# A change to a kernel

A Trainium2 kernel in Tile. Each change is traced through the code before it is run; then its result is given, and at the end why.

## The inputs

From the reference program:

~~~python
D_MODEL = 1024
BATCH = 1
SEQ = 256
DEPTH = 2
GRID_W = 64
NORM_EPS = 1e-6
NA_HEADS = 8
NA_HEAD_DIM = 64
NA_WIDTH = NA_HEADS * NA_HEAD_DIM
NA_KH_MAX = 8
NA_KW = 16
SSD_D_INNER = D_MODEL
SSD_HEAD_DIM = 64
SSD_HEADS = SSD_D_INNER // SSD_HEAD_DIM
SSD_GROUPS = 4
SSD_STATE = 128
SSD_CONV = 4
SSD_CHUNK = 128
SSD_CONV_DIM = SSD_D_INNER + 2 * SSD_GROUPS * SSD_STATE
DT_MIN = 0.001
DT_MAX = 0.1
EVEN_SPLITS = [NA_WIDTH, 2 * NA_WIDTH, 3 * NA_WIDTH,
               3 * NA_WIDTH + SSD_D_INNER,
               3 * NA_WIDTH + SSD_D_INNER + SSD_CONV_DIM]
EVEN_IN_WIDTH = 3 * NA_WIDTH + SSD_D_INNER + SSD_CONV_DIM + 2 * SSD_HEADS
EVEN_MIX_WIDTH = NA_WIDTH + SSD_D_INNER
GQA_HEADS = 16
GQA_KV_HEADS = 4
GQA_HEAD_DIM = 64
GQA_Q_WIDTH = GQA_HEADS * GQA_HEAD_DIM
GQA_KV_WIDTH = GQA_KV_HEADS * GQA_HEAD_DIM
ODD_IN_WIDTH = GQA_Q_WIDTH + 2 * GQA_KV_WIDTH
ROPE_THETA = 10000.0
Q_BLOCK = 128
FFN_HIDDEN = -(-8 * D_MODEL // (3 * 256)) * 256
N_ODD = DEPTH // 2
def setup_inputs(seed=0):
    out = dict(first_inputs(seed))
    for name, value in second_inputs(seed + 1).items():
        if name != "x":
            out[name + "_2"] = value
    return out
def setup_inputs(seed=0):
    import zlib
    import numpy as np
    out = dict(_drawn_inputs(seed))
    spreads = {}
    factors = {'na_q_norm': 8.0,
     'na_k_norm': 8.0,
     'na_rel_bias': 8.0,
     'ssd_conv_b': 4.103,
     'ssd_D': 6.524,
     'ssd_out_norm': 3.158,
     'odd_mix_norm': 8.0,
     'gqa_q_norm': 8.0,
     'gqa_k_norm': 8.0,
     'ffn_norm': 2.9,
     'g_attn_grp_2': 21.872,
     'g_pool_grp_2': 22.448,
     'g_ple_2': 20.202,
     'g_mix_pre_2': 8.0,
     'pool_scale_2': 8.0,
     'g_mix_post_2': 8.0,
     'g_ffn_pre_2': 8.0,
     'g_ffn_post_2': 8.0}
    for name, (base, spread) in spreads.items():
        noise = np.random.default_rng([zlib.crc32(name.encode()), seed]).standard_normal(out[name].shape)
        drawn = base * np.exp(spread * noise) if base else spread * noise
        out[name] = __import__('jax').numpy.asarray(drawn.astype(out[name].dtype))
    for name, factor in factors.items():
        out[name] = (out[name] * factor).astype(out[name].dtype)
    return out
~~~

## The kernel

This version passes the check below. Parts that the changes do not touch are left out, as marked.

~~~python
import math
from contextlib import ExitStack
import concourse.bass as bass
import concourse.tile as tile
from concourse import mybir
from concourse._compat import with_exitstack
F32 = mybir.dt.float32
F32R = mybir.dt.float32r
I32 = mybir.dt.int32
AF = mybir.ActivationFunctionType
ALU = mybir.AluOpType
AX = mybir.AxisListType
PSUM = bass.MemoryType.PSUM
P = 128
D = 1024
T = 256
NT = 2
KD = 8
FF = 2816
FC = 11
FK = 22
EPS = 1e-6
NEG = -1.0e30
PV = {}
# ... lines 25 to 32 left out
NPV = _o
BV = {}
# ... lines 35 to 38 left out
NBV = _o
CV = {}
_o = 0
for _n, _w in (
    ("ident", 128), ("ones", 128), ("up", 128), ("lo", 128), ("sgt", 128), ("slt", 128),
    ("namask", 256), ("causal", 256), ("cos", 128), ("sin", 128),
):
    CV[_n] = (_o, _o + _w)
    _o += _w
NCV = _o
@with_exitstack
def model_kernel(ctx, tc, a, out, stop=None):
    nc = tc.nc
    vec, act, pe, gp = nc.vector, nc.scalar, nc.tensor, nc.gpsimd
    cpool = ctx.enter_context(tc.tile_pool(name="cpool", bufs=1))
    wraw = ctx.enter_context(tc.tile_pool(name="wraw", bufs=3))
    wsp = ctx.enter_context(tc.tile_pool(name="wsp", bufs=6))
    sm = ctx.enter_context(tc.tile_pool(name="sm", bufs=2))
    ps = ctx.enter_context(tc.tile_pool(name="ps", bufs=4, space=PSUM))
    x = [cpool.tile([P, D], F32, tag=f"x{t}", name=f"x{t}") for t in range(NT)]
    pv = cpool.tile([P, NPV], F32, tag="pv", name="pv")
    cst = cpool.tile([P, NCV], F32, tag="cst", name="cst")
    bv = cpool.tile([P, NBV], F32, tag="bv", name="bv")
    def pcol(name, i):
        o = PV[name][0] + i
        return pv[:, o:o + 1]
    def cc(name):
        return cst[:, CV[name][0]:CV[name][1]]
    def brow(name):
        return bv[:, BV[name][0]:BV[name][1]]
    ident = cc("ident")
    mhalf = cpool.tile([P, 16], F32, tag="mhalf", name="mhalf")
    gp.memset(mhalf, -0.5)
    def acc_tile(nm):
        return ps.tile([P, 512], F32, tag="acc", name=nm, bufs=4)
    def sc_tile(nm):
        return ps.tile([P, 512], F32, tag="sc", name=nm, bufs=2)
    def tp_tile(nm):
        return ps.tile([P, 512], F32, tag="tp", name=nm, bufs=2)
    def wload(src, k0, kn, nm, cols=512):
        raw = wraw.tile([P, 4, 512], F32, tag="raw", name=f"raw_{nm}_{k0}")
        nc.sync.dma_start(raw[:, 0:kn, 0:cols], src[:, k0:k0 + kn, :])
        res = []
        for i in range(0, kn, 2):
            n = min(2, kn - i)
            wh = wsp.tile([P, 2, 512], F32R, tag="wh", name=f"wh_{nm}_{k0 + i}")
            wl = wsp.tile([P, 2, 512], F32R, tag="wl", name=f"wl_{nm}_{k0 + i}")
            act.copy(wh[:, 0:n, 0:cols], raw[:, i:i + n, 0:cols])
            vec.tensor_tensor(out=wl[:, 0:n, 0:cols], in0=raw[:, i:i + n, 0:cols],
                              in1=wh[:, 0:n, 0:cols].bitcast(F32), op=ALU.subtract)
            for j in range(n):
                res.append((wh[:, j, 0:cols], wl[:, j, 0:cols]))
        return res
    def mm3(acc, x2, w2, start, stop):
        pe.matmul(acc, lhsT=x2[0], rhs=w2[0], start=start, stop=False)
        pe.matmul(acc, lhsT=x2[0], rhs=w2[1], start=False, stop=False)
        pe.matmul(acc, lhsT=x2[1], rhs=w2[0], start=False, stop=stop)
    def run(gen, n=None):
        while n is None or n > 0:
            try:
                next(gen)
            except StopIteration:
                return
            if n is not None:
                n -= 1
    def gemm(src, K, xf, done, nm, touter=0, kfirst=0, klast=None, accs=None, cols=512, pre=None):
        klast = K if klast is None else klast
        if accs is None:
            accs = [acc_tile(f"acc_{nm}_{t}") for t in range(NT)]
        pend = []
        for k0 in range(kfirst, klast, 4):
            kn = min(4, klast - k0)
            ws = pre if pre is not None and k0 == 0 else wload(src, k0, kn, nm, cols)
            for i in range(kn):
                k = k0 + i
                if klast == K and k >= K - touter:
                    pend.append((k, ws[i]))
                    continue
                for t in range(NT):
                    mm3(accs[t][:, 0:cols], xf(k, t), ws[i], k == 0, k == K - 1)
                if k == K - 1:
                    for t in range(NT):
                        done(t, accs[t])
                yield
        if pend:
            for t in range(NT):
                for k, w in pend:
                    mm3(accs[t][:, 0:cols], xf(k, t), w, k == 0, k == K - 1)
                done(t, accs[t])
                yield
    def gp_rms(ss_ap, n, width, nm):
        ms = sm.tile([P, n], F32, tag="gms", name=f"ms_{nm}", bufs=4)
        r = sm.tile([P, n], F32, tag="gr", name=f"r_{nm}", bufs=8)
        gp.tensor_scalar(out=ms, in0=ss_ap, scalar1=1.0 / width, scalar2=EPS, op0=ALU.mult, op1=ALU.add)
        gp.tensor_tensor(out=r, in0=ms, in1=mhalf[:, 0:n], op=ALU.pow)
        return r
    def sqsum(src, acc_ap, nm):
        j = sm.tile([P, 512], F32, tag="junk", name=f"junk_{nm}", bufs=1)
        act.activation(j[:, 0:src.shape[-1]], src, AF.Square, accum_out=acc_ap)
    def softplus(v, n, nm):
        nv = sm.tile([P, n], F32, tag="sp0", name=f"sp0_{nm}", bufs=1)
        e = sm.tile([P, n], F32, tag="sp1", name=f"sp1_{nm}", bufs=1)
        z = sm.tile([P, n], F32, tag="sp2", name=f"sp2_{nm}", bufs=1)
        q = sm.tile([P, n], F32, tag="sp3", name=f"sp3_{nm}", bufs=1)
        z2 = sm.tile([P, n], F32, tag="sp4", name=f"sp4_{nm}", bufs=1)
        vec.scalar_tensor_tensor(out=nv, in0=v, scalar=-1.0, in1=v, op0=ALU.mult, op1=ALU.min)
        act.activation(e, nv, AF.Exp)
        vec.tensor_scalar(out=z, in0=e, scalar1=2.0, scalar2=None, op0=ALU.add)
        vec.reciprocal(out=z, in_=z)
        vec.tensor_tensor(out=z, in0=z, in1=e, op=ALU.mult)
        vec.tensor_tensor(out=z2, in0=z, in1=z, op=ALU.mult)
        vec.tensor_scalar(out=q, in0=z2, scalar1=1.0 / 17.0, scalar2=None, op0=ALU.mult)
        for d in (15, 13, 11, 9, 7, 5, 3):
            vec.scalar_tensor_tensor(out=q, in0=q, scalar=1.0 / d, in1=z2, op0=ALU.add, op1=ALU.mult)
        vec.scalar_tensor_tensor(out=q, in0=q, scalar=1.0, in1=z, op0=ALU.add, op1=ALU.mult)
        vec.tensor_scalar(out=z2, in0=v, scalar1=0.0, scalar2=None, op0=ALU.max)
        vec.scalar_tensor_tensor(out=q, in0=q, scalar=2.0, in1=z2, op0=ALU.mult, op1=ALU.add)
        return q
    def split_T(src, t, dst, kbase, gname, g0, nm, n=4):
        tp = tp_tile(f"tp_{nm}")
        for j in range(n):
            pe.transpose(tp[:, j * P:(j + 1) * P], src[:, j * P:(j + 1) * P], ident)
        if gname is None:
            h = dst[0][:, t, kbase:kbase + n, :]
            l = dst[1][:, t, kbase:kbase + n, :]
            tv = tp[:, 0:n * P].rearrange("p (k c) -> p k c", k=n)
            act.copy(h, tv)
            vec.tensor_tensor(out=l, in0=tv, in1=h.bitcast(F32), op=ALU.subtract)
            return
        for j in range(n):
            tv = tp[:, j * P:(j + 1) * P]
            h = dst[0][:, t, kbase + j, :]
            l = dst[1][:, t, kbase + j, :]
            g = pcol(gname, g0 + j)
# ... lines 173 to 175 left out
    def xT_alloc(nm):
        return tuple(cpool.tile([P, NT, KD, P], F32R, tag=f"xT{s}", name=f"xT{s}_{nm}") for s in "hl")
    def xT_acc(xT):
        return lambda k, t: (xT[0][:, t, k, :], xT[1][:, t, k, :])
    class Prep:
        def __init__(self, gname, nm):
            self.g, self.nm = gname, nm
            self.xT = xT_alloc(nm)
            self.ss = [sm.tile([P, 2], F32, tag=f"ss{t}", name=f"ss{t}_{nm}") for t in range(NT)]
            self.r = [None, None]
            self.cnt = [0, 0]
        def half(self, n, t):
            xh = x[t][:, n * 512:(n + 1) * 512]
            split_T(xh, t, self.xT, 4 * n, self.g, 4 * n, f"{self.nm}_{n}_{t}")
            sqsum(xh, self.ss[t][:, n:n + 1], f"{self.nm}_{n}_{t}")
            self.cnt[t] += 1
            if self.cnt[t] == 2:
                s = sm.tile([P, 1], F32, tag="sst", name=f"sst_{self.nm}_{t}")
                gp.tensor_tensor(out=s, in0=self.ss[t][:, 0:1], in1=self.ss[t][:, 1:2], op=ALU.add)
                self.r[t] = gp_rms(s, 1, D, f"{self.nm}_{t}")
    def resid(n, t, acc):
        xh = x[t][:, n * 512:(n + 1) * 512]
        vec.tensor_tensor(out=xh, in0=acc, in1=xh, op=ALU.add)
    def ffn_up(pool, src, xT, r, nm, touter0=0):
        hT = []
        for c in range(FC):
            hh = pool.tile([P, NT, 2, P], F32R, tag=f"hh{c}", name=f"hh{c}_{nm}")
            hl = pool.tile([P, NT, 2, P], F32R, tag=f"hl{c}", name=f"hl{c}_{nm}")
            hT.append((hh, hl))
        rh, rc = [], []
        for t in range(NT):
            u = sm.tile([P, 1], F32, tag="rh", name=f"rh_{nm}_{t}", bufs=4)
            v = sm.tile([P, 1], F32, tag="rc", name=f"rc_{nm}_{t}", bufs=4)
            gp.tensor_scalar(out=u, in0=r[t], scalar1=0.5, scalar2=None, op0=ALU.mult)
            gp.tensor_tensor(out=v, in0=u, in1=r[t], op=ALU.mult)
            rh.append(u)
            rc.append(v)
        for c in range(FC):
            hids = [None, None]
            def done(t, acc, c=c, hids=hids):
                th = pool.tile([P, 256], F32, tag="th", name=f"th_{nm}_{c}_{t}", bufs=2)
                tg = pool.tile([P, 256], F32, tag="tg", name=f"tg_{nm}_{c}_{t}", bufs=2)
                hid = pool.tile([P, 256], F32, tag="hid", name=f"hid_{nm}_{c}_{t}", bufs=3)
                act.activation(th, acc[:, 0:256], AF.Tanh, scale=rh[t])
                vec.scalar_tensor_tensor(out=tg, in0=th, scalar=1.0, in1=acc[:, 0:256],
                                         op0=ALU.add, op1=ALU.mult)
                vec.scalar_tensor_tensor(out=hid, in0=acc[:, 256:512], scalar=rc[t], in1=tg,
                                         op0=ALU.mult, op1=ALU.mult)
                hids[t] = hid
                if t == 1:
                    tp = tp_tile(f"tph_{nm}_{c}")
                    tv = tp.rearrange("p (t k c) -> p t k c", t=2, k=2)
                    for tt in range(NT):
                        for j in range(2):
                            pe.transpose(tv[:, tt, j, :], hids[tt][:, j * P:(j + 1) * P], ident)
                    act.copy(hT[c][0], tv)
                    vec.tensor_tensor(out=hT[c][1], in0=tv, in1=hT[c][0].bitcast(F32), op=ALU.subtract)
            run(gemm(src[c], KD, xT_acc(xT), done, f"{nm}u{c}", touter=touter0 if c == 0 else 0))
        return lambda k, t: (hT[k // 2][0][:, t, k % 2, :], hT[k // 2][1][:, t, k % 2, :])
    def attn_unit(pool, nm, qk, nk, bias, vf, oap, after=None):
        KT = nk // P
        n = 2 * KT
        st = {}
        def scores():
            sc = sc_tile(f"sc_{nm}")
            sv = sc[:, 0:2 * nk].rearrange("p (h k) -> p h k", h=2)
            for h in range(2):
                qk(h, sv[:, h, :])
            p = pool.tile([P, 512], F32, tag="sp", name=f"p_{nm}", bufs=3)
            pvw = p[:, 0:2 * nk].rearrange("p (h k) -> p h k", h=2)
            src = sv
            if bias is not None:
                vec.tensor_tensor(out=pvw, in0=sv, in1=bias(), op=ALU.add)
                src = pvw
            mx = sm.tile([P, 2], F32, tag="mx", name=f"mx_{nm}", bufs=4)
            su = sm.tile([P, 2], F32, tag="su", name=f"su_{nm}", bufs=4)
            vec.tensor_reduce(out=mx, in_=src, axis=AX.X, op=ALU.max, negate=True)
            for h in range(2):
                act.activation(pvw[:, h, :], src[:, h, :], AF.Exp, bias=mx[:, h:h + 1],
                               accum_out=su[:, h:h + 1])
            vec.reciprocal(out=su, in_=su)
            st.update(p=p, su=su)
        def transposes():
            tp = tp_tile(f"pt_{nm}")
            for i in range(n):
                pe.transpose(tp[:, i * P:(i + 1) * P], st["p"][:, i * P:(i + 1) * P], ident)
            pT = pool.tile([P, 512], F32, tag="pT", name=f"pT_{nm}", bufs=2)
            act.copy(pT[:, 0:n * P], tp[:, 0:n * P])
            st["pT"] = pT
        def values():
            o = tp_tile(f"o_{nm}")
            ov = o[:, 0:128].rearrange("p (h d) -> p h d", h=2)
            for h in range(2):
                for kt in range(KT):
                    i = h * KT + kt
                    pe.matmul(ov[:, h, :], lhsT=st["pT"][:, i * P:(i + 1) * P], rhs=vf(h, kt),
                              start=kt == 0, stop=kt == KT - 1)
            vec.tensor_tensor(out=oap, in0=ov, in1=st["su"].unsqueeze(2).to_broadcast([P, 2, 64]), op=ALU.mult)
            if after is not None:
                after()
        return scores, transposes, values
    def pipeline(units, dist):
        for slot in range(len(units) + dist[-1]):
            for j, d in enumerate(dist):
                if 0 <= slot - d < len(units):
                    units[slot - d][j]()
            yield
    def weave(main, other, plan):
        for n in plan:
            run(main, 1)
            run(other, n)
        run(main)
        run(other)
    with ExitStack() as ph:
        E = ph.enter_context(tc.tile_pool(name="E", bufs=1))
        h0 = cpool.tile([P, KD, T], F32R, tag="xTh", name="h0")
        l0 = cpool.tile([P, KD, T], F32R, tag="xTl", name="l0")
        nc.sync.dma_start(pv, a["pvec"])
        warm = sm.tile([P, 1], F32, tag="warm", name="warm", bufs=1)
        act.activation(warm, mhalf[:, 0:1], AF.Exp)
        xts = [E.tile([P, 4, T], F32, tag="xs", name=f"xt{i}", bufs=2) for i in range(2)]
        ws_q = []
        for i in range(4):
            nc.sync.dma_start(xts[i // 2][:, 2 * (i % 2):2 * (i % 2) + 2], a["xT"][:, 2 * i:2 * i + 2])
            if i < 2:
                ws_q += wload(a["w_qkz"][0], 2 * i, 2, "e0")
            for k in (2 * i, 2 * i + 1):
                xt = xts[k // 4][:, k % 4, :]
                g = pcol("g_even", k)
                vec.tensor_scalar(out=h0[:, k, :], in0=xt, scalar1=g, scalar2=None, op0=ALU.mult)
                vec.scalar_tensor_tensor(out=l0[:, k, :], in0=xt, scalar=g,
                                         in1=h0[:, k, :].bitcast(F32), op0=ALU.mult, op1=ALU.subtract)
        def x0(k, t):
            return (h0[:, k, t * P:(t + 1) * P], l0[:, k, t * P:(t + 1) * P])
        for t in range(NT):
            nc.sync.dma_start(x[t], a["x"][t])
        nc.sync.dma_start(cst, a["consts"])
        nc.sync.dma_start(bv, a["bvec"].partition_broadcast(P))
        ss = sm.tile([P, 2], F32, tag="ss0", name="ss_in")
        rbc = E.tile([P, T], F32, tag="rbc", name="rbc")
        rps = sc_tile("rps")
        r0, rh0 = [], []
        for t in range(NT):
            j = E.tile([P, D], F32, tag="cb3", name=f"xj{t}", bufs=3)
            act.activation(j, x[t], AF.Square, accum_out=ss[:, t:t + 1])
            r = gp_rms(ss[:, t:t + 1], 1, D, f"in{t}")
            r0.append(r)
            u = sm.tile([P, 1], F32, tag="rh0", name=f"rh0_{t}")
            gp.tensor_scalar(out=u, in0=r, scalar1=0.5, scalar2=None, op0=ALU.mult)
            rh0.append(u)
            dg = E.tile([P, P], F32, tag="cy", name=f"dg{t}", bufs=2)
            vec.tensor_scalar(out=dg, in0=ident, scalar1=r, scalar2=None, op0=ALU.mult)
            pe.matmul(rps[:, t * P:(t + 1) * P], lhsT=cc("ones"), rhs=dg, start=True, stop=True)
        act.copy(rbc, rps[:, 0:T])
        cw = sm.tile([P, 64], F32, tag="cw", name="cw", bufs=1)
        cb = sm.tile([P, 16], F32, tag="cb", name="cb", bufs=1)
        gp.tensor_scalar(out=cw, in0=pv[:, PV["conv_w"][0]:PV["conv_w"][1]], scalar1=0.5, scalar2=None, op0=ALU.mult)
        gp.tensor_scalar(out=cb, in0=pv[:, PV["conv_b"][0]:PV["conv_b"][1]], scalar1=0.5, scalar2=None, op0=ALU.mult)
        xpads = []
        for i in range(3):
            xp = E.tile([P, 260], F32, tag=f"xp{i}", name=f"xp{i}")
            gp.memset(xp[:, 0:2], 0.0)
            gp.memset(xp[:, 258:260], 0.0)
            xpads.append(xp)
        bc = [E.tile([P, 2, T], F32, tag="bc", name=f"bc{i}", bufs=4) for i in range(4)]
        xs = [E.tile([P, D], F32, tag="xs", name=f"xs{t}", bufs=2) for t in range(NT)]
        def xbc_chunk(c):
            accs = [acc_tile(f"xbc{c}_{j}") for j in range(4)]
            for k0 in range(0, KD, 4):
                ws = wload(a["w_xbc"][c], k0, 4, f"xbc{c}")
                for i in range(4):
                    k = k0 + i
                    wh, wl = ws[i]
                    for j in range(4):
                        cs = slice(j * P, (j + 1) * P)
                        d = accs[j][:, 0:T]
                        pe.matmul(d, lhsT=wh[:, cs], rhs=h0[:, k, :], start=k == 0, stop=False)
                        pe.matmul(d, lhsT=wh[:, cs], rhs=l0[:, k, :], start=False, stop=False)
                        pe.matmul(d, lhsT=wl[:, cs], rhs=h0[:, k, :], start=False, stop=k == KD - 1)
                    if k < KD - 1:
                        yield
            sT = []
            for j in range(4):
                ch = c * 4 + j
                xp = xpads[j % 3]
                vec.tensor_tensor(out=xp[:, 2:258], in0=accs[j][:, 0:T], in1=rbc, op=ALU.mult)
                y = E.tile([P, T], F32, tag="cy", name=f"cy{ch}", bufs=2)
                act.activation(y, xp[:, 0:T], AF.Identity, scale=cw[:, ch:ch + 1], bias=cb[:, ch:ch + 1])
                for k in range(1, 4):
                    vec.scalar_tensor_tensor(out=y, in0=xp[:, k:k + T], scalar=cw[:, k * 16 + ch:k * 16 + ch + 1],
                                             in1=y, op0=ALU.mult, op1=ALU.add)
                th = E.tile([P, T], F32, tag="cth", name=f"cth{ch}", bufs=2)
                act.activation(th, y, AF.Tanh)
                if c >= 2:
                    dst = bc[(c - 2) * 2 + j // 2][:, j % 2, :]
                else:
                    dst = E.tile([P, T], F32, tag="xsT", name=f"xsT{ch}", bufs=4)
                    sT.append(dst)
                vec.scalar_tensor_tensor(out=dst, in0=th, scalar=1.0, in1=y, op0=ALU.add, op1=ALU.mult)
            if c < 2:
                for t in range(NT):
                    tp = tp_tile(f"txs{c}_{t}")
                    for j in range(4):
                        pe.transpose(tp[:, j * P:(j + 1) * P], sT[j][:, t * P:(t + 1) * P], ident)
                    act.copy(xs[t][:, c * 512:(c + 1) * 512], tp)
            yield
        qkv = [[E.tile([P, 512], F32, tag="q2", name=f"qkv{c}_{t}", bufs=6) for t in range(NT)] for c in range(3)]
        def done_qk(c):
            def done(t, acc):
                s = qkv[c][t]
                act.activation(s, acc, AF.Copy, scale=r0[t])
                j = E.tile([P, 512], F32, tag="sp", name=f"qj{c}_{t}", bufs=3)
                act.activation(j, s, AF.Square)
                s8 = sm.tile([P, 8], F32, tag="s8", name=f"s8_{c}_{t}")
                vec.tensor_reduce(out=s8, in_=j.rearrange("p (h d) -> p h d", h=8), axis=AX.X, op=ALU.add)
                r8 = gp_rms(s8, 8, 64, f"qk{c}_{t}")
                sv = s.rearrange("p (h d) -> p h d", h=8)
                gp.tensor_tensor(out=sv, in0=sv, in1=r8.unsqueeze(2).to_broadcast([P, 8, 64]), op=ALU.mult)
            return done
        dv = sm.tile([P, NT, 2, 16], F32, tag="dv", name="dv", bufs=1)
        def done_v(i):
            def done(t, acc):
                act.activation(qkv[2][t][:, i * 256:(i + 1) * 256], acc[:, 0:256], AF.Copy, scale=r0[t])
                vec.scalar_tensor_tensor(out=dv[:, t, i, :], in0=acc[:, 256:272], scalar=r0[t],
                                         in1=brow("dt_bias")[:, i * 16:(i + 1) * 16], op0=ALU.mult, op1=ALU.add)
            return done
        qkT = []
        gq8 = sm.tile([P, 1], F32, tag="gq8", name="gq8", bufs=1)
        gp.tensor_scalar(out=gq8, in0=pcol("na_q", 0), scalar1=0.125, scalar2=None, op0=ALU.mult)
        def qk_T(c):
            halves = []
            for i in range(2):
                qt = E.tile([P, 2, T], F32, tag="y2", name=f"qkT{c}_{i}", bufs=4)
                tp = tp_tile(f"tqk{c}_{i}")
                tv = tp.rearrange("p (j t c) -> p j t c", j=2, t=2)
                for t in range(NT):
                    for j in range(2):
                        pe.transpose(tv[:, j, t, :], qkv[c][t][:, (2 * i + j) * P:(2 * i + j + 1) * P], ident)
                act.activation(qt, tp.rearrange("p (j s) -> p j s", j=2), AF.Copy,
                               scale=gq8 if c == 0 else pcol("na_k", 0))
                halves.append(qt)
            qkT.append(halves)
        run(gemm(a["w_qkz"][0], KD, x0, done_qk(0), "e0", pre=ws_q))
        run(xbc_chunk(2))
        run(gemm(a["w_qkz"][1], KD, x0, done_qk(1), "e1"))
        qk_T(0)
        run(xbc_chunk(3))
        run(gemm(a["w_vdt"][0], KD, x0, done_v(0), "ev0", cols=272))
        run(gemm(a["w_vdt"][1], KD, x0, done_v(1), "ev1", cols=272))
        qk_T(1)
        dtv = softplus(dv.rearrange("p t d h -> p (t d h)"), NT * 32, "dt").rearrange("p (t d h) -> p t d h", t=2, d=2)
        eA = sm.tile([P, 32], F32, tag="eA", name="eA", bufs=1)
        act.activation(eA, brow("A_log"), AF.Exp)
        av = sm.tile([P, NT, 2, 16], F32, tag="av", name="av", bufs=1)
# ... lines 430 to 435 left out
        eac = sm.tile([P, 4, 16], F32, tag="eac", name="eac", bufs=1)
        act.activation(eac, cps[:, 0:64].rearrange("p (i h) -> p i h", i=4), AF.Exp)
        ea = {1: eac[:, 0, :], 0: eac[:, 2, :]}
        wde = sm.tile([P, 2, 16], F32, tag="wde", name="wde", bufs=1)
        vec.tensor_tensor(out=wde[:, 0, :], in0=eac[:, 1, :], in1=dtv[:, 0, 0, :], op=ALU.mult)
        vec.tensor_tensor(out=wde[:, 1, :], in0=eac[:, 3, :], in1=dtv[:, 1, 1, :], op=ALU.mult)
        nao = [E.tile([P, 512], F32, tag=f"nao{t}", name=f"nao{t}") for t in range(NT)]
        mA = tuple(E.tile([P, NT, 4, P], F32R, tag=f"mA{s}", name=f"mA{s}") for s in "hl")
        def na_unit(t, pr):
            i, e = pr // 2, pr % 2
            def bias():
                b = E.tile([P, 2, T], F32, tag="am", name=f"nab{t}_{pr}", bufs=4)
                nc.sync.dma_start(b, a["na_bias"][t, pr])
                gp.tensor_tensor(out=b, in0=b, in1=cc("namask").unsqueeze(1).to_broadcast([P, 2, T]), op=ALU.add)
                return b
            def qk(h, acc):
                s = slice(e * 64, (e + 1) * 64)
                pe.matmul(acc, lhsT=qkT[0][i][s, h, t * P:(t + 1) * P], rhs=qkT[1][i][s, h, :], start=True, stop=True)
# ... lines 454 to 462 left out
        cbd = E.tile([P, NT, 4, P], F32, tag="cb3", name="cbd", bufs=3)
        cbo = E.tile([P, NT, 4, P], F32, tag="cb3", name="cbo", bufs=3)
        for s in range(NT):
            for gp2 in range(2):
# ... lines 467 to 471 left out
                gs = slice(2 * gp2, 2 * gp2 + 2)
                act.copy(cbd[:, s, gs, :], sv[:, :, s * P:(s + 1) * P])
                act.copy(cbo[:, s, gs, :], sv[:, :, (1 - s) * P:(2 - s) * P])
        ysb, ops, mB = {}, {}, []
        def ssd_unit(t, g):
# ... lines 477 to 482 left out
            def decays():
                sc = tp_tile(f"seg{t}_{g}")
                for d in range(2):
                    am = E.tile([P, 4, P], F32, tag="am", name=f"am{t}_{g}_{d}", bufs=4)
# ... lines 487 to 490 left out
                dw = E.tile([P, 4, P], F32, tag="q2", name=f"dw{t}_{g}", bufs=6)
# ... lines 492 to 497 left out
                m = E.tile([P, 4, P], F32, tag="sp", name=f"m{t}_{g}", bufs=3)
# ... lines 499 to 501 left out
                if gi == 0:
                    we = E.tile([P, 8, 64], F32, tag="q2", name=f"xe_{t}_{hf}", bufs=6)
                    gp.tensor_tensor(out=we, in0=xs[so][:, cs].rearrange("p (h d) -> p h d", h=8),
                                     in1=wde[:, so, hs].unsqueeze(2).to_broadcast([P, 8, 64]), op=ALU.mult)
                    xD = E.tile([P, 8, 64], F32, tag="bc", name=f"xD_{t}_{hf}", bufs=4)
# ... lines 507 to 510 left out
            def products():
# ... lines 512 to 522 left out
                if gi == 1:
                    y = E.tile([P, 8, 64], F32, tag="y2", name=f"y_{t}_{hf}", bufs=4)
# ... lines 525 to 532 left out
        def done_z(c):
            def done(t, acc):
                zh = E.tile([P, 512], F32, tag="bc", name=f"zh{c}_{t}", bufs=4)
                tz = E.tile([P, 512], F32, tag="pT", name=f"tz{c}_{t}", bufs=2)
                act.activation(zh, acc, AF.Copy, scale=rh0[t])
                act.activation(tz, acc, AF.Tanh, scale=rh0[t])
                vec.scalar_tensor_tensor(out=zh, in0=tz, scalar=1.0, in1=zh, op0=ALU.add, op1=ALU.mult)
                zg[t, c] = zh
                gate(t, c)
            return done
        def gate(t, c):
# ... lines 544 to 547 left out
            s2 = sm.tile([P, 2], F32, tag="s2", name=f"s2_{c}_{t}")
# ... lines 549 to 554 left out
            if len(mB) == c:
                mB.append((E.tile([P, NT, 4, P], F32R, tag="mBh0", name=f"mBh{c}") if c == 0 else
                           E.tile([P, NT, 4, P], F32R, tag="xs", name=f"mBh{c}", bufs=2),
                           E.tile([P, NT, 4, P], F32R, tag="cb3", name=f"mBl{c}", bufs=3)))
# ... lines 559 to 561 left out
        def zgen():
            for c in range(2):
                yield from gemm(a["w_qkz"][2 + c], KD, x0, done_z(c), f"z{c}")
        weave(ssd, zgen(), [2] * 8)
        mixs = [mA, mB[0], mB[1]]
        def mixf(k, t):
            m = mixs[k // 4]
            return (m[0][:, t, k % 4, :], m[1][:, t, k % 4, :])
# ... lines 570 to 573 left out
                def done(t, acc, n=n):
                    resid(n, t, acc)
                    prep.half(n, t)
                run(gemm(a["w_out_e"][n], 12, mixf, done, f"eo{n}", kfirst=k0, klast=k1, accs=accs[n]))
    def dump():
        for t in range(NT):
            nc.sync.dma_start(out[t], x[t])
    if stop == 1:
        return dump()
    def w2_plain(src, hf, gname, nm):
        prep = Prep(gname, nm)
        for n in range(2):
            def done(t, acc, n=n):
                resid(n, t, acc)
                prep.half(n, t)
            run(gemm(src[n], FK, hf, done, f"{nm}d{n}"))
        return prep
    with tc.tile_pool(name="F0", bufs=1) as F:
# ... lines 592 to 595 left out
    with tc.tile_pool(name="O", bufs=1) as O:
        tabs = {}
        for nm in ("gq", "gk"):
            g = brow(nm)
            if nm == "gq":
                gs = O.tile([P, 64], F32, tag="gs", name="gs")
                gp.tensor_scalar(out=gs, in0=g, scalar1=0.125, scalar2=None, op0=ALU.mult)
                g = gs
            C = O.tile([P, NT, 64], F32, tag=f"C{nm}", name=f"C{nm}")
            S = O.tile([P, NT, 64], F32, tag=f"S{nm}", name=f"S{nm}")
            gp.tensor_tensor(out=C, in0=cc("cos").rearrange("p (t d) -> p t d", t=2),
                             in1=g.unsqueeze(1).to_broadcast([P, NT, 64]), op=ALU.mult)
            sv = cc("sin").rearrange("p (t d) -> p t d", t=2)
            for t in range(NT):
                for e in range(2):
                    gp.tensor_tensor(out=S[:, t, e::2], in0=sv[:, t, e::2], in1=g[:, 1 - e::2], op=ALU.mult)
            tabs[nm] = (C, S)
        def rope(src, nh, t, tab, nm):
            C, S = tabs[tab]
            j = O.tile([P, 512], F32, tag="rj", name=f"rj_{nm}", bufs=1)
            jv = j[:, 0:nh * 64].rearrange("p (h d) -> p h d", h=nh)
            act.activation(jv, src, AF.Square)
            s8 = sm.tile([P, nh], F32, tag="s8", name=f"s8_{nm}")
            vec.tensor_reduce(out=s8, in_=jv, axis=AX.X, op=ALU.add)
            r8 = gp_rms(s8, nh, 64, nm)
            q = O.tile([P, 512], F32, tag="rq", name=f"rq_{nm}", bufs=2)
            qv = q[:, 0:nh * 64].rearrange("p (h d) -> p h d", h=nh)
            tm = O.tile([P, 512], F32, tag="rt", name=f"rt_{nm}", bufs=2)
            tv = tm[:, 0:nh * 64].rearrange("p (h d) -> p h d", h=nh)
            gp.tensor_tensor(out=qv, in0=src, in1=C[:, t, :].unsqueeze(1).to_broadcast([P, nh, 64]), op=ALU.mult)
            for e in range(2):
                vec.tensor_tensor(out=tv[:, :, e::2], in0=src[:, :, 1 - e::2],
                                  in1=S[:, t, e::2].unsqueeze(1).to_broadcast([P, nh, 32]), op=ALU.mult)
            vec.tensor_tensor(out=qv, in0=qv, in1=tv, op=ALU.add)
            return q, qv, r8.unsqueeze(2).to_broadcast([P, nh, 64])
        kT = O.tile([P, 4, T], F32, tag="kT", name="kT")
        vv = [None, None]
        rr = prep.r
        xf = xT_acc(prep.xT)
        def done_kv(t, acc):
            ks = O.tile([P, 512], F32, tag="q2", name=f"kv{t}", bufs=4)
            act.activation(ks, acc, AF.Copy, scale=rr[t])
            vv[t] = ks
            kd = O.tile([P, 4, 2, 64], F32, tag="kd", name=f"kd{t}", bufs=2)
            q, qv, r8 = rope(ks[:, 0:256].rearrange("p (h d) -> p h d", h=4), 4, t, "gk", f"k{t}")
            for e in range(2):
                vec.tensor_tensor(out=kd[:, :, e, :], in0=qv, in1=r8, op=ALU.mult)
            tp = tp_tile(f"tk{t}")
            for g in range(4):
                pe.transpose(tp[:, g * P:(g + 1) * P], kd[:, g, :, :].rearrange("p e d -> p (e d)"), ident)
            act.copy(kT[:, :, t * P:(t + 1) * P], tp.rearrange("p (g s) -> p g s", g=4))
        qT = [O.tile([P, NT, 4, P], F32, tag=f"qT{c}", name=f"qT{c}") for c in range(2)]
        def done_q(c):
            def done(t, acc):
                qs = O.tile([P, 512], F32, tag="q2", name=f"q{c}_{t}", bufs=4)
                act.activation(qs, acc, AF.Copy, scale=rr[t])
                q, qv, r8 = rope(qs.rearrange("p (h d) -> p h d", h=8), 8, t, "gq", f"q{c}_{t}")
                vec.tensor_tensor(out=qv, in0=qv, in1=r8, op=ALU.mult)
                tp = tp_tile(f"tq{c}_{t}")
                for j in range(4):
                    pe.transpose(tp[:, j * P:(j + 1) * P], q[:, j * P:(j + 1) * P], ident)
                act.copy(qT[c][:, t, :, :], tp.rearrange("p (j s) -> p j s", j=4))
            return done
        ot = [O.tile([P, D], F32, tag=f"ot{t}", name=f"ot{t}") for t in range(NT)]
        mo = tuple(O.tile([P, NT, KD, P], F32R, tag=f"mo{s}", name=f"mo{s}") for s in "hl")
        def ga_unit(c, t, pr):
            i, e = pr // 2, pr % 2
            def qk(h, acc):
                s = slice(e * 64, (e + 1) * 64)
                pe.matmul(acc, lhsT=qT[c][s, t, 2 * (i % 2) + h, :], rhs=kT[s, i, :], start=True, stop=True)
            return attn_unit(O, f"ga{t}_{pr}", qk, T, None,
                             lambda h, kt: vv[kt][:, 256 + i * 64:256 + (i + 1) * 64],
                             ot[t].rearrange("p (j e d) -> p j e d", e=2, d=64)[:, 2 * i:2 * i + 2, e, :],
                             after=(lambda: split_T(ot[t][:, c * 512:(c + 1) * 512], t, mo, 4 * c, None, 0,
                                                    f"ot{c}_{t}")) if pr % 4 == 3 else None)
        prep = Prep("g_ffn1", "f1")
        accs = [[acc_tile(f"oo{n}_{t}") for t in range(NT)] for n in range(2)]
        def ogen(k0):
            for n in range(2):
                def done(t, acc, n=n):
                    resid(n, t, acc)
                    prep.half(n, t)
                yield from gemm(a["w_out_o"][n], KD, xT_acc(mo), done, f"oo{n}", kfirst=k0, klast=k0 + 4, accs=accs[n])
        run(gemm(a["w_qkv_o"][1], KD, xf, done_q(0), "oq0"))
        run(gemm(a["w_qkv_o"][0], KD, xf, done_kv, "okv"))
        og = gemm(a["w_qkv_o"][2], KD, xf, done_q(1), "oq1")
        run(og, 3)
        ga = pipeline([ga_unit(c, t, pr) for c in range(2) for t in range(NT) for pr in range(4 * c, 4 * c + 4)],
                      (0, 2, 3))
        for _ in range(5):
            run(ga, 1)
            run(og, 1)
        run(ga, 7)
        weave(ga, ogen(0), [1] * 8)
        run(ogen(4))
    if stop == 3:
        return dump()
    with tc.tile_pool(name="F1", bufs=1) as F:
        hf = ffn_up(F, a["w13_1"], prep.xT, prep.r, "fb")
        prep = w2_plain(a["w2_1"], hf, "g_mixpre", "mp")
    if stop == 4:
        return dump()
    LP = ctx.enter_context(tc.tile_pool(name="LP", bufs=1))
    eg = [LP.tile([P, D], F32, tag=f"eg{t}", name=f"eg{t}") for t in range(NT)]
    class Post:
        def __init__(self, gb, nxt, nm):
            self.gb, self.nxt, self.nm = gb, nxt, nm
            self.ss = [sm.tile([P, 2], F32, tag=f"ps{t}", name=f"ps{t}_{nm}") for t in range(NT)]
            self.tm = {}
        def half(self, n, t, acc):
            sqsum(acc, self.ss[t][:, n:n + 1], f"{self.nm}_{n}_{t}")
            tm = LP.tile([P, 512], F32, tag="ptm", name=f"ptm_{self.nm}_{n}_{t}", bufs=4)
            vec.tensor_tensor(out=tm, in0=acc, in1=self.gb[:, n * 512:(n + 1) * 512], op=ALU.mult)
            self.tm[n, t] = tm
            if (0, t) in self.tm and (1, t) in self.tm:
                s = sm.tile([P, 1], F32, tag="sst", name=f"sst_{self.nm}_{t}")
                gp.tensor_tensor(out=s, in0=self.ss[t][:, 0:1], in1=self.ss[t][:, 1:2], op=ALU.add)
                r = gp_rms(s, 1, D, f"{self.nm}_{t}")
                for m in range(2):
                    xh = x[t][:, m * 512:(m + 1) * 512]
                    vec.scalar_tensor_tensor(out=xh, in0=self.tm[m, t], scalar=r, in1=xh, op0=ALU.mult, op1=ALU.add)
                    self.nxt(m, t)
    gpl = LP.tile([P, D], F32, tag="gpl", name="gpl")
    nc.sync.dma_start(gpl, a["g_ple"].partition_broadcast(P))
    ess = [sm.tile([P, 2], F32, tag=f"es{t}", name=f"ess{t}", bufs=1) for t in range(NT)]
    def ppgen():
        pw = wload(a["pT"], 0, 2, "pT", 256)
        for n in range(2):
            def done(t, acc, n=n):
                sqsum(acc, ess[t][:, n:n + 1], f"e{n}_{t}")
                vec.tensor_tensor(out=eg[t][:, n * 512:(n + 1) * 512], in0=acc,
                                  in1=gpl[:, n * 512:(n + 1) * 512], op=ALU.mult)
            yield from gemm(a["w_pleproj"][n], 2, lambda k, t: tuple(w[:, t * P:(t + 1) * P] for w in pw[k]),
                            done, f"pp{n}")
        for t in range(NT):
            s = sm.tile([P, 1], F32, tag="sst", name=f"sse{t}")
            gp.tensor_tensor(out=s, in0=ess[t][:, 0:1], in1=ess[t][:, 1:2], op=ALU.add)
            r = gp_rms(s, 1, D, f"e{t}")
            vec.tensor_scalar(out=eg[t], in0=eg[t], scalar1=r, scalar2=0.5, op0=ALU.mult, op1=ALU.mult)
    gmp = LP.tile([P, D], F32, tag="gpost", name="gmp", bufs=1)
    nc.sync.dma_start(gmp, a["g_mix_post"].partition_broadcast(P))
    with tc.tile_pool(name="S", bufs=1) as S:
        psc = S.tile([P, 512], F32, tag="psc", name="psc")
        nc.sync.dma_start(psc, a["pool_scale"].partition_broadcast(P))
        band = S.tile([P, 4, 384], F32, tag="band", name="band")
        nc.sync.dma_start(band, a["band"])
        wpl = S.tile([P, 4, P], F32, tag="wpl", name="wpl")
# ... lines 743 to 746 left out
        for t in range(NT):
            v = sm.tile([P, 1], F32, tag="rc", name=f"r8_{t}", bufs=4)
            gp.tensor_scalar(out=v, in0=rr[t], scalar1=0.125, scalar2=None, op0=ALU.mult)
            r8.append(v)
        qa = [S.tile([P, 8, 66], F32, tag=f"qa{t}", name=f"qa{t}") for t in range(NT)]
        ka = [S.tile([P, 8, 66], F32, tag=f"ka{t}", name=f"ka{t}") for t in range(NT)]
        qaT = S.tile([P, 8, T], F32, tag="qaT", name="qaT")
        kaT = S.tile([P, 8, T], F32, tag="kaT", name="kaT")
        vs = [S.tile([P, 512], F32, tag=f"vs{t}", name=f"vs{t}") for t in range(NT)]
        fv = sm.tile([P, NT, 8], F32, tag="fv", name="fv", bufs=1)
        def done_qf(i):
            def done(t, acc):
                act.activation(qa[t][:, 4 * i:4 * i + 4, 0:64], acc[:, 0:256].rearrange("p (h d) -> p h d", h=4),
                               AF.Copy, scale=rr[t])
                vec.scalar_tensor_tensor(out=fv[:, t, 4 * i:4 * i + 4], in0=acc[:, 256:260], scalar=rr[t],
                                         in1=brow("b_f")[:, 4 * i:4 * i + 4], op0=ALU.mult, op1=ALU.add)
            return done
        def aug_T(c, t):
            aug, dT = (qa, qaT) if c == 0 else (ka, kaT)
            for i in range(2):
                tp = tp_tile(f"ta{c}_{t}_{i}")
                for j in range(4):
                    pe.transpose(tp[0:66, j * P:(j + 1) * P], aug[t][:, 4 * i + j, :], ident)
                act.copy(dT[0:66, 4 * i:4 * i + 4, t * P:(t + 1) * P],
                         tp[0:66, :].rearrange("p (j s) -> p j s", j=4))
        run(gemm(a["w_qf"][0], KD, xf, done_qf(0), "sq0", cols=260))
        run(gemm(a["w_qf"][1], KD, xf, done_qf(1), "sq1", cols=260))
        fn = sm.tile([P, NT * 8], F32, tag="fn", name="fn", bufs=1)
        vec.tensor_scalar(out=fn, in0=fv.rearrange("p t h -> p (t h)"), scalar1=-1.0, scalar2=None, op0=ALU.mult)
        sp = softplus(fn, NT * 8, "lf")
        cps = sc_tile("ccum")
        pe.matmul(cps[:, 0:8], lhsT=cc("up"), rhs=sp[:, 0:8], start=True, stop=True)
# ... lines 779 to 786 left out
        def done_k(t, acc):
            act.activation(ka[t][:, :, 0:64], acc.rearrange("p (h d) -> p h d", h=8), AF.Copy, scale=r8[t])
            aug_T(1, t)
# ... lines 790 to 792 left out
        us = [S.tile([P, 512], F32, tag=f"us{t}", name=f"us{t}") for t in range(NT)]
        run(gemm(a["w_kvu"][2], KD, xf, lambda t, acc: act.activation(us[t], acc, AF.Copy, scale=rr[t]), "su"))
        at = [S.tile([P, 512], F32, tag=f"qa{t}", name=f"at{t}") for t in range(NT)]
        m2 = [tuple(S.tile([P, NT, 4, P], F32R, tag=f"m2{s}{i}", name=f"m2{s}{i}") for s in "hl") for i in range(2)]
        def grp_norm(buf, t, i, gname, nm):
            s1 = sm.tile([P, 1], F32, tag="sst", name=f"s1_{nm}")
            sqsum(buf, s1, nm)
            r = gp_rms(s1, 1, 512, nm)
            vec.tensor_scalar(out=buf, in0=buf, scalar1=r, scalar2=None, op0=ALU.mult)
            split_T(buf, t, m2[i], 0, gname, 0, nm)
        yT = S.tile([P, 4, T], F32, tag="yT", name="yT")
        for i in range(2):
            yps = sc_tile(f"yps{i}")
            yv = yps.rearrange("p (g s) -> p g s", g=2)
            for gi in range(2):
# ... lines 808 to 811 left out
                pe.matmul(yv[:, gi, P:T], lhsT=us[1][:, cs], rhs=band[:, g, T:384], start=False, stop=True)
            act.copy(yT[:, 2 * i:2 * i + 2, :], yv)
        for t in range(NT):
            mps = sc_tile(f"mps{t}")
# ... lines 816 to 820 left out
        def fa_unit(t, pr):
            nk = (t + 1) * P
            def qk(h, acc):
                hd = 2 * pr + h
                pe.matmul(acc, lhsT=qaT[0:66, hd, t * P:(t + 1) * P], rhs=kaT[0:66, hd, 0:nk], start=True, stop=True)
            return attn_unit(S, f"fa{t}_{pr}", qk, nk,
                             lambda: cc("causal")[:, T - nk:T].unsqueeze(1).to_broadcast([P, 2, nk]),
                             lambda h, kt: vs[kt][:, (2 * pr + h) * 64:(2 * pr + h + 1) * 64],
                             at[t][:, pr * P:(pr + 1) * P].rearrange("p (h d) -> p h d", h=2),
                             after=(lambda: grp_norm(at[t], t, 0, "g_agrp", f"at{t}")) if pr == 3 else None)
# ... lines 831 to 833 left out
        def pool_first(k, t):
            m = m2[1 - k // 4]
            return (m[0][:, t, k % 4, :], m[1][:, t, k % 4, :])
        def sogen():
            for n in range(2):
                yield from gemm(a["w_out2"][n], KD, pool_first, None, f"so{n}", kfirst=0, klast=4, accs=accs[n])
# ... lines 840 to 842 left out
        for _ in range(3):
# ... lines 844 to 853 left out
    gfp = LP.tile([P, D], F32, tag="gpost", name="gfp", bufs=1)
    nc.sync.dma_start(gfp, a["g_ffn_post"].partition_broadcast(P))
    with tc.tile_pool(name="F2", bufs=1) as F:
        hf = ffn_up(F, a["w_gu2"], prep.xT, prep.r, "fc", touter0=8)
        xTl = xT_alloc("pg")
        def nxt(m, t):
            split_T(x[t][:, m * 512:(m + 1) * 512], t, xTl, 4 * m, None, 0, f"pg{m}_{t}")
            xh = x[t][:, m * 512:(m + 1) * 512]
            vec.tensor_tensor(out=xh, in0=xh, in1=eg[t][:, m * 512:(m + 1) * 512], op=ALU.add)
# ... lines 863 to 865 left out
    with tc.tile_pool(name="G", bufs=1) as G:
        for n in range(2):
            def done(t, acc, n=n):
                s = slice(n * 512, (n + 1) * 512)
                th = G.tile([P, 512], F32, tag="gth", name=f"gth{n}_{t}", bufs=2)
                act.activation(th, acc, AF.Tanh, scale=0.5)
                vec.tensor_tensor(out=th, in0=th, in1=eg[t][:, s], op=ALU.mult)
                vec.tensor_tensor(out=th, in0=th, in1=x[t][:, s], op=ALU.add)
                nc.sync.dma_start(out[t][:, s], th)
            run(gemm(a["w_plegate"][n], KD, xT_acc(xTl), done, f"pg{n}", touter=8 if n == 0 else 4))
def _layout(inputs):
# ... lines 877 to 881 left out
    def chunks(w, n=512):
        K, N = w.shape
        return ca(w.reshape(K // P, P, N // n, n).transpose(2, 1, 0, 3))
    def pairs(g, u):
        K, N = g.shape
        gu = np.stack([g.reshape(K // P, P, N // 256, 256), u.reshape(K // P, P, N // 256, 256)], axis=3)
        return ca(gu.transpose(2, 1, 0, 3, 4).reshape(N // 256, P, K // P, 512))
    def pvec(v):
        return v.reshape(-1, P).T
# ... lines 891 to 907 left out
    namask = np.tile(np.where(inwin, 0.0, NEG), (2, 4))
# ... lines 909 to 913 left out
    sin = np.repeat(np.sin(ang), 2, axis=1) * np.tile([-1.0, 1.0], 32)
# ... lines 915 to 959 left out
def kernel(**inputs):
# ... lines 961 to 967 left out
    for name, arr in _layout(inputs).items():
        arrays[f"in_{name}_dram"] = arr
        args[name] = nc.dram_tensor(f"in_{name}_dram", arr.shape, _mybir.dt.from_np(arr.dtype),
                                    kind="ExternalInput").ap()
    res = nc.dram_tensor("out_0_dram", (NT, P, D), F32, kind="ExternalOutput").ap()
# ... lines 973 to 977 left out
~~~

## The check

Each version is built for the chip and then run in the instruction-level simulator with its race detector on. The run must end, and the outputs must be finite and agree with the reference within bounds. A version can fail by a data race, a semaphore race, a deadlock, NaN or inf, wrong values, a read of memory that it has not written, or a refusal by the build. The simulator fills memory that was never written with NaN and refuses most reads of bytes that still belong to an earlier tile. Tile gives a tile its slot at its first write; tiles of one tag take their slots in the order in which the code first writes them, while other ready work may be reordered; a deadlock over slots is found when the kernel is built. The race detector takes semaphore waits and drains, with what follows from them, as order. Queue order serves between TensorE's matmuls and transposes, except in the row-tile case below; on another engine it does not order a compute instruction's write after an earlier compute instruction's read, whatever the distance. It also counts as data races, when nothing orders them, two engines on one PSUM bank and 32-partition quadrant, reads included; two matmuls from different row tiles of one tiling mode into one bank and quadrant; and two Pool instructions in which different Q7 cores both read or both write the same 16 partitions, the cores being counted from each operand's start partition. A wait on an engine's compute instruction covers its earlier compute instructions. Most reads of SBUF or PSUM bytes last written under another tensor's name are refused, padding included.

## Change 1, to the kernel above

~~~diff
--- before.py
+++ after.py
@@ -93,6 +93,18 @@
         pe.matmul(acc, lhsT=x2[0], rhs=w2[0], start=start, stop=False)
         pe.matmul(acc, lhsT=x2[0], rhs=w2[1], start=False, stop=False)
         pe.matmul(acc, lhsT=x2[1], rhs=w2[0], start=False, stop=stop)
+    later = []
+    def defer(n, fn):
+        later.append([n, fn])
+    def tick():
+        for e in later:
+            e[0] -= 1
+        for e in [e for e in later if e[0] <= 0]:
+            later.remove(e)
+            e[1]()
+    def flush():
+        while later:
+            tick()
     def run(gen, n=None):
         while n is None or n > 0:
             try:
@@ -119,12 +131,14 @@
                 if k == K - 1:
                     for t in range(NT):
                         done(t, accs[t])
+                tick()
                 yield
         if pend:
             for t in range(NT):
                 for k, w in pend:
                     mm3(accs[t][:, 0:cols], xf(k, t), w, k == 0, k == K - 1)
                 done(t, accs[t])
+                tick()
                 yield
     def gp_rms(ss_ap, n, width, nm):
         ms = sm.tile([P, n], F32, tag="gms", name=f"ms_{nm}", bufs=4)
@@ -279,6 +293,7 @@
             for j, d in enumerate(dist):
                 if 0 <= slot - d < len(units):
                     units[slot - d][j]()
+            tick()
             yield
     def weave(main, other, plan):
         for n in plan:
@@ -353,6 +368,7 @@
                         pe.matmul(d, lhsT=wh[:, cs], rhs=l0[:, k, :], start=False, stop=False)
                         pe.matmul(d, lhsT=wl[:, cs], rhs=h0[:, k, :], start=False, stop=k == KD - 1)
                     if k < KD - 1:
+                        tick()
                         yield
             sT = []
             for j in range(4):
@@ -378,6 +394,7 @@
                     for j in range(4):
                         pe.transpose(tp[:, j * P:(j + 1) * P], sT[j][:, t * P:(t + 1) * P], ident)
                     act.copy(xs[t][:, c * 512:(c + 1) * 512], tp)
+            tick()
             yield
         qkv = [[E.tile([P, 512], F32, tag="q2", name=f"qkv{c}_{t}", bufs=6) for t in range(NT)] for c in range(3)]
         def done_qk(c):
@@ -640,10 +657,12 @@
             q, qv, r8 = rope(ks[:, 0:256].rearrange("p (h d) -> p h d", h=4), 4, t, "gk", f"k{t}")
             for e in range(2):
                 vec.tensor_tensor(out=kd[:, :, e, :], in0=qv, in1=r8, op=ALU.mult)
-            tp = tp_tile(f"tk{t}")
-            for g in range(4):
-                pe.transpose(tp[:, g * P:(g + 1) * P], kd[:, g, :, :].rearrange("p e d -> p (e d)"), ident)
-            act.copy(kT[:, :, t * P:(t + 1) * P], tp.rearrange("p (g s) -> p g s", g=4))
+            def fin():
+                tp = tp_tile(f"tk{t}")
+                for g in range(4):
+                    pe.transpose(tp[:, g * P:(g + 1) * P], kd[:, g, :, :].rearrange("p e d -> p (e d)"), ident)
+                act.copy(kT[:, :, t * P:(t + 1) * P], tp.rearrange("p (g s) -> p g s", g=4))
+            defer(4, fin)
         qT = [O.tile([P, NT, 4, P], F32, tag=f"qT{c}", name=f"qT{c}") for c in range(2)]
         def done_q(c):
             def done(t, acc):
@@ -651,10 +670,12 @@
                 act.activation(qs, acc, AF.Copy, scale=rr[t])
                 q, qv, r8 = rope(qs.rearrange("p (h d) -> p h d", h=8), 8, t, "gq", f"q{c}_{t}")
                 vec.tensor_tensor(out=qv, in0=qv, in1=r8, op=ALU.mult)
-                tp = tp_tile(f"tq{c}_{t}")
-                for j in range(4):
-                    pe.transpose(tp[:, j * P:(j + 1) * P], q[:, j * P:(j + 1) * P], ident)
-                act.copy(qT[c][:, t, :, :], tp.rearrange("p (j s) -> p j s", j=4))
+                def fin():
+                    tp = tp_tile(f"tq{c}_{t}")
+                    for j in range(4):
+                        pe.transpose(tp[:, j * P:(j + 1) * P], q[:, j * P:(j + 1) * P], ident)
+                    act.copy(qT[c][:, t, :, :], tp.rearrange("p (j s) -> p j s", j=4))
+                defer(5 + t, fin)
             return done
         ot = [O.tile([P, D], F32, tag=f"ot{t}", name=f"ot{t}") for t in range(NT)]
         mo = tuple(O.tile([P, NT, KD, P], F32R, tag=f"mo{s}", name=f"mo{s}") for s in "hl")
~~~

### Trace

1. Hunks in the diff's order, without judgement.
 a. After `mm3`: a list `later` plus `defer`, `tick` and `flush`. These are Python only and touch no buffer.
 b. `gemm`: `tick()` before the `yield` of each k and before the `yield` of each `pend` trip.
 c. `pipeline`: `tick()` at the end of each slot, after that slot's unit stages.
 d. `xbc_chunk`: `tick()` before both yields.
 e. `done_kv`: the four transposes of `kd` into a `tp` bank and the copy into `kT` move into `fin`, with `defer(4, fin)`.
 f. `done_q`: the four transposes of `q` and the copy into `qT[c][:, t]` move into `fin`, with `defer(5 + t, fin)`.

2. Helper mechanics. `tick` lowers every count by one, then runs the entries that satisfy `e[0] <= 0`. `later.remove(e)` compares lists by value: two entries may share a count, but their functions are different objects, so the right entry is removed. `flush` has no printed caller, so each `fin` must be reached by ordinary ticks; steps 5 to 7 count them.

3. Hunks b and d before phase O. The only printed `defer` calls are in `done_kv` and `done_q`. In the E and F0 phases `later` is empty, so each tick does nothing and the emitted instructions are unchanged.

4. Do the closures bind the right values? `fin` in `done_kv` uses `t` and `kd`, which are a parameter and a local of one call of `done_kv`. `fin` in `done_q` uses `t`, `q` and `c`, which are fixed per call of `done` and `done_q`. No loop variable is captured late, because `g` and `j` are loops inside `fin`. This suspicion closes.

5. First trips: `run(gemm(a["w_qkv_o"][1], KD, xf, done_q(0), "oq0"))`. K is 8 and touter is 0, so `pend` stays empty. At k = 7, `done(0)` defers 5 and `done(1)` defers 6; the tick of the same k leaves 4 and 5. The `okv` gemm follows: k = 0 leaves 3 and 4, k = 1 leaves 2 and 3, k = 2 leaves 1 and 2. At k = 3 `fin` for q0_0 runs, and at k = 4 `fin` for q0_1 runs. Thus `qT[0]` is fully written in program order during the `okv` gemm.

6. Middle: at k = 7 of `okv`, `done_kv(0)` and `done_kv(1)` defer 4 and 4, and the tick leaves 3 and 3. Then `run(og, 3)` runs k = 0, 1, 2 of `oq1`: the counts become 2, 1, 0. At k = 2 both `fin`s run, before the yield. `kT[:, :, 0:128]` and `kT[:, :, 128:256]` are therefore written before the first slot of `ga`. That closes the `kT` reads of unit 0.

7. Last deferral, `done_q(1)`. `run(og, 3)` used k = 0 to 2. The loop `for _ in range(5): run(ga, 1); run(og, 1)` gives:
 - slot 0, then k = 3
 - slot 1, then k = 4
 - slot 2, then k = 5
 - slot 3, then k = 6
 - slot 4, then k = 7
 At k = 7 `done(0)` defers 5 and `done(1)` defers 6, and the tick of that k leaves 4 and 5. The next line is `run(ga, 7)`, slots 5 to 11, where only `pipeline` ticks:
 - end of slot 5: 3 and 4
 - end of slot 6: 2 and 3
 - end of slot 7: 1 and 2
 - end of slot 8: 0 and 1, so `fin` for q1_0 runs here
 - end of slot 9: `fin` for q1_1 runs.

8. When does the first reader of `qT[1]` come? Units are listed `for c in range(2) for t in range(NT) for pr in range(4 * c, 4 * c + 4)`. Indices 0 to 3 are c = 0, t = 0; 4 to 7 are c = 0, t = 1; 8 to 11 are c = 1, t = 0; 12 to 15 are c = 1, t = 1. With dist (0, 2, 3), slot 8 runs `units[8][0]()`, which is `scores` for c = 1, t = 0, pr = 4. There i = 2 and e = 0, so the line `pe.matmul(acc, lhsT=qT[c][s, t, 2 * (i % 2) + h, :], rhs=kT[s, i, :], ...)` reads `qT[1][0:64, 0, 0, :]` and `qT[1][0:64, 0, 1, :]`.

9. Order inside slot 8. The body of `pipeline` is the loop over `dist` first, then `tick()`, then `yield`. So the matmul of step 8 is traced first, and the only write of `qT[1][:, 0]`, `act.copy(qT[c][:, t, :, :], ...)` in `fin`, is traced afterwards in the same slot. Could another tick have run in between? The stages of `attn_unit` and `split_T`'s printed lines call no tick, and `og` is not advanced during `run(ga, 7)`. Nothing adds the missing tick: the count at the entry of slot 8 is 1.

10. Does any earlier write supply those bytes? `qT[1]` is a fresh tile of tag `qT1` in pool `O`, and no memset of it is printed. Tile derives dependencies from the accesses in the order traced, so a later copy becomes a write after the read, not a source for it. The read therefore finds a tile with no write behind it: NaN fill, or bytes that an earlier pool's tile wrote. Before the change the copy stood inside `done`, at k = 7 after slot 4, which preceded slot 8.

11. The t = 1 half: units 12 to 15 begin at slot 12, inside `weave`, and `fin` for q1_1 ran at the end of slot 9. That half is ordered correctly, but only after `qT[1]` has already been read.

12. Pool slots. Tag `rq` has 2 bufs and the order is q0_0, q0_1, k0, k1, q1_0, q1_1. The `fin`s of q0_0 and q0_1 are traced at k = 3 and 4 of `okv`, before k0 needs a slot at k = 7. `kd` has 2 bufs and exactly two tiles. Each moved `tp` tile is written and copied out inside one `fin`, so no `tp` tile stays open across stages. No cycle over slots appears. Operands keep their engines and shapes: transposes of fp32 by `ident` into PSUM, then a ScalarE copy to SBUF.

13. Weighing. The unwritten read in step 9 is certain on every schedule, because it is fixed by the order of the Python calls; the other places close. The failure is expected as the score matmul of unit 8 reading `qT[1]` before it is written, most likely reported as a read of unwritten or foreign memory. A smaller chance is that the build itself rejects a tile read before its first write, or that NaN is named instead.

Verdict before the run: it reads memory that it has not written, or goes out of bounds (chance of passing: 3 in 100).

### Result

The version read memory that it had not written, or went out of bounds.

~~~text
RuntimeError: Attempt to read data for sbuf tensor qT1_3735 (id: 663) accessed memory that's potentially conflicting with
  - hl2_fa_2249 (line 217, id: 389)
~~~

## Trying a fix

Step 9 found this: the refused read of qT1_3735 (id 663) still meets hl2_fa_2249 (id 389). A repair must supply the first `qT[1]` half by the end of slot 7; one less in `defer(5 + t, fin)` does so and keeps the deferral.

~~~diff
--- before.py
+++ after.py
@@ -676,5 +676,5 @@
                         pe.transpose(tp[:, j * P:(j + 1) * P], q[:, j * P:(j + 1) * P], ident)
                     act.copy(qT[c][:, t, :, :], tp.rearrange("p (j s) -> p j s", j=4))
-                defer(5 + t, fin)
+                defer(4 + t, fin)
             return done
         ot = [O.tile([P, D], F32, tag=f"ot{t}", name=f"ot{t}") for t in range(NT)]
~~~

The tick at k = 7 of `oq1` leaves 3 and 4, so the copies into `qT[1]` are traced at the ends of slots 7 and 8, before their readers in slots 8 and 12. For `qT[0]` they move to k = 2 and 3 of `okv`, still before slot 0. The `kT` counts stay. Each `tp` tile is closed inside its `fin`, and the `rq` order is unchanged. The small remaining risk is a second fault hidden behind the first. Chance of passing: 95 in 100.

The patched version passed the check.

The run confirms that, with one tick less, the check finds no fault; the patched version was not run on a chip. The patch cures the fault by placing the copy before its reader in the code. It gives up one tick of deferral, for `qT[0]` as well as `qT[1]`. Another place, not run, is `pipeline`: a `tick()` ahead of the stages of each slot would run `fin` before the slot 8 scores.

## Why change 1 failed

The deciding rule comes from the check's description: the simulator refuses most reads of bytes that still belong to an earlier tile, and this matmul's read is refused. By step 10, dependencies follow the order in which accesses are traced, so a copy traced after its reader cannot be that reader's source. Before the change the copy stood inside `done`, after slot 4.

A chip would be harmed too (not run): the matmul would take the old FFN bytes as queries, and no semaphore brings the copy first, because Tile orders the copy as a write after that matmul's read.

The trace in hindsight. The real cause was reached, and steps 7 to 9 decided it. A recount gives the same values for steps 5 to 8.

Step 10 left open whether the read meets NaN fill or an earlier tile's bytes; the result settles it as an earlier tile. It also shows that the build did not refuse the read, the smaller chance in step 13. The patched version passed, so the check found no second fault behind this one, in line with the places that step 12 closed.

To carry over. When a change defers a write that a later read needs by a count of ticks, run the count by hand to the slot of the first such read, and check whether the tick stands before or after that slot's work.
